# A change to a kernel

A Trainium2 kernel in raw Bass. Each change is traced through the code before it is run; then its result is given, and at the end why.

## The inputs

From the reference program:

~~~python
D_MODEL = 1024
BATCH = 1
SEQ = 1024
DEPTH = 1
PLE_DIM = 256
GDN_HEADS = 4
GDN_HEAD_DIM = 128
GDN_WIDTH = GDN_HEADS * GDN_HEAD_DIM
GDN_CONV = 4
GDN_CHUNK = 64
SB_HEADS = 8
SB_HEAD_DIM = 64
SB_WIDTH = SB_HEADS * SB_HEAD_DIM
SB_BLOCK = 128
D_MIX = GDN_WIDTH + SB_WIDTH
IN_COLS = 4 * GDN_WIDTH + 2 * GDN_HEADS + 3 * SB_WIDTH
N_GROUPS = 8
EXPERTS_PER_GROUP = 8
N_EXPERTS = N_GROUPS * EXPERTS_PER_GROUP
TOP_K = 2
D_EXPERT = D_MODEL // 4
MOE_BLOCK = 128
EPS = 1e-6
kernel_name = 'hybrid_gdn_stickbreak_hmoe_block'
_drawn_inputs = setup_inputs
def setup_inputs(seed: int = 0) -> dict:
    key = jax.random.key(seed)
    ks = jax.random.split(key, 22)
    f32 = jnp.float32
    def normal(k, shape, scale):
        return jax.random.normal(k, shape, f32) * scale
    def gain(k, shape):
        return 1.0 + 0.02 * jax.random.normal(k, shape, f32)
    return {
        'x': normal(ks[0], (BATCH, SEQ, D_MODEL), 1.0),
        'p': normal(ks[1], (DEPTH, BATCH, SEQ, PLE_DIM), 1.0),
        'ln_mix': gain(ks[2], (DEPTH, D_MODEL)),
        'w_in': normal(ks[3], (DEPTH, D_MODEL, IN_COLS), D_MODEL ** -0.5),
        'conv_w': normal(ks[4], (DEPTH, GDN_CONV, 3 * GDN_WIDTH), GDN_CONV ** -0.5),
        'a_log': jnp.log(jax.random.uniform(ks[5], (DEPTH, GDN_HEADS), f32, 1.0, 16.0)),
        'dt_bias': normal(ks[6], (DEPTH, GDN_HEADS), 0.1),
        'gdn_norm_w': gain(ks[7], (DEPTH, GDN_HEAD_DIM)),
        'sb_norm_w': gain(ks[8], (DEPTH, SB_HEAD_DIM)),
        'w_out': normal(ks[9], (DEPTH, D_MIX, D_MODEL), D_MIX ** -0.5),
        'ln_moe': gain(ks[10], (DEPTH, D_MODEL)),
        'w_router_group': normal(ks[11], (DEPTH, D_MODEL, N_GROUPS), D_MODEL ** -0.5),
        'b_router_group': normal(ks[12], (DEPTH, N_GROUPS), 0.01),
        'w_router_expert': normal(ks[13], (DEPTH, D_MODEL, N_EXPERTS), D_MODEL ** -0.5),
        'b_router_expert': normal(ks[14], (DEPTH, N_EXPERTS), 0.01),
        'w_expert_gate': normal(ks[15], (DEPTH, N_EXPERTS, D_MODEL, D_EXPERT), D_MODEL ** -0.5),
        'w_expert_up': normal(ks[16], (DEPTH, N_EXPERTS, D_MODEL, D_EXPERT), D_MODEL ** -0.5),
        'w_expert_down': normal(ks[17], (DEPTH, N_EXPERTS, D_EXPERT, D_MODEL), D_EXPERT ** -0.5),
        'ln_ple': gain(ks[18], (DEPTH, D_MODEL)),
        'w_ple_gate': normal(ks[19], (DEPTH, D_MODEL, D_MODEL), D_MODEL ** -0.5),
        'w_ple_proj': normal(ks[20], (DEPTH, PLE_DIM, D_MODEL), PLE_DIM ** -0.5),
        'ln_final': gain(ks[21], (D_MODEL,)),
    }
def setup_inputs(seed=0):
    import zlib
    import numpy as np
    out = dict(_drawn_inputs(seed))
    spreads = {}
    factors = {'a_log': 5.089,
     'dt_bias': 8.0,
     'gdn_norm_w': 5.471,
     'sb_norm_w': 3.176,
     'ln_moe': 3.077,
     'b_router_group': 6.598,
     'b_router_expert': 6.183,
     'ln_ple': 8.0,
     'ln_final': 2.748}
    for name, (base, spread) in spreads.items():
        noise = np.random.default_rng([zlib.crc32(name.encode()), seed]).standard_normal(out[name].shape)
        drawn = base * np.exp(spread * noise) if base else spread * noise
        out[name] = jnp.asarray(drawn.astype(out[name].dtype))
    for name, factor in factors.items():
        out[name] = (out[name] * factor).astype(out[name].dtype)
    return out
~~~

## The kernel

This version passes the check below. Parts that the changes do not touch are left out, as marked.

~~~python
import numpy as np
import concourse.bass as bass
from concourse import mybir
from contextlib import ExitStack
F32 = mybir.dt.float32
BF16 = mybir.dt.bfloat16
I32 = mybir.dt.int32
U32 = mybir.dt.uint32
ALU = mybir.AluOpType
ACT = mybir.ActivationFunctionType
AX = mybir.AxisListType
ds = bass.ds
P = 128
SEQ, D = 1024, 1024
NT = SEQ // P
KT = D // P
GH, GD, CONV = 4, 128, 4
GW = GH * GD
SH, SD = 8, 64
# ... lines 20 to 29 left out
NG, EPG, NE, DE, PLE = 8, 8, 64, 256, 256
EPS = 1e-6
# ... lines 32 to 44 left out
def stage_front(nc, A, S):
    x, w_in = A["x"], A["w_in"][0]
# ... lines 47 to 52 left out
    ident, v_sb, mx = S["ident"], S["v_sb"], S["mx"]
# ... lines 54 to 59 left out
    with ExitStack() as ctx:
        sb = lambda n, s, d=F32: ctx.enter_context(nc.sbuf_tensor(n, s, d))
        pb = lambda n, s, d=F32: ctx.enter_context(nc.psum_tensor(n, s, d))
        sems = []
        def sem(n):
            sems.append(nc.alloc_semaphore(n))
            return sems[-1]
# ... lines 67 to 71 left out
        y_sb = sb("y_sb", [P, 2, SEQ])
# ... lines 73 to 94 left out
        x_sb = mx
        z_sb = mx[:, 0:NT // 2, :].rearrange("p a (b n) -> p (a b) n", b=2)
        xn = [row_b[:, s].rearrange("p n m -> p (n m)")[:, 0:D] for s in range(2)]
# ... lines 98 to 129 left out
        with nc.Block() as block:
            @block.sync
            def _(sp):
# ... lines 133 to 212 left out
            def _(pe):
                def transposes(t):
                    pe.wait_ge(xn_done, t + 1)
                    if t >= 2:
                        pe.wait_ge(hT_done, t - 1)
                    for k in range(KT):
                        last = pe.transpose(pst[t % 2][:, k, :], xn[t % 2][:, k::KT], ident[:])
                    last.then_inc(tr_done, 1)
                def project(ct, half):
                    s = ct % 2
                    if half == 0:
                        pe.wait_ge(w_in_sem[s], 16 * (ct // 2 + 1))
                        if ct >= 2:
                            pe.wait_ge(ch_copied, ct - 1)
                    pe.wait_ge(hT_done, NT // 2 if ct == 0 and half == 0 else NT)
                    c = slice(half * 512, half * 512 + 512)
                    for k in range(KT):
                        last = pe.matmul(ps[s][:, c], w_ct[:, s, k, :], hT[:, k, c], start=k == 0, stop=k == KT - 1)
                    if half:
                        last.then_inc(ch_done, 1)
# ... lines 233 to 292 left out
            def _(act):
# ... lines 294 to 357 left out
            def _(dve):
# ... lines 359 to 384 left out
                step = [0]
# ... lines 386 to 469 left out
            def _(pool):
                pool.memset(neghalf[:], -0.5).then_inc(nh_done, 1)
                pool.wait_ge(nh_done, 1)
                for t in range(NT):
                    pool.wait_ge(ss_done, t + 1)
                    pool.tensor_scalar(rsx[:, t:t + 1], ssx[:, t:t + 1], 1.0 / D, EPS, ALU.mult, ALU.add).then_inc(ms_done, 1)
                    pool.wait_ge(ms_done, t + 1)
                    pool.tensor_tensor(rsx[:, t:t + 1], rsx[:, t:t + 1], neghalf[:], ALU.pow).then_inc(rs_done, 1)
                for c in range(NT):
                    hs = slice(c * GH, (c + 1) * GH)
                    pool.wait_ge(mat_done, c + 1)
                    pool.affine_select(out=decay_qk[:, hs], in_=decay_qk[:, hs], compare_op=ALU.is_ge, fill=0.0, base=0,
                                       pattern=[[0, GH], [1, P]], channel_multiplier=-1)
                    pool.affine_select(out=decay_kk[:, hs], in_=decay_kk[:, hs], compare_op=ALU.is_gt, fill=0.0, base=0,
                                       pattern=[[0, GH], [1, P]], channel_multiplier=-1).then_inc(sel_done, 1)
# ... lines 485 to 488 left out
def stage_mixers(nc, A, S):
    ident, masks, dmask = S["ident"], S["masks"], S["dmask"]
# ... lines 491 to 495 left out
    v_sb, mx, x_diag = S["v_sb"], S["mx"], S["x_diag"]
# ... lines 497 to 499 left out
    with ExitStack() as ctx:
        sb = lambda n, s, d=F32: ctx.enter_context(nc.sbuf_tensor(n, s, d))
        pb = lambda n, s, d=F32: ctx.enter_context(nc.psum_tensor(n, s, d))
        sem = lambda n: ctx.enter_context(nc.semaphore(n))
# ... lines 504 to 524 left out
        passed = sem("passed")
        pool_step = sem("pool_step")
        qk_done, vt_done, kt_done, xt_done, XT_ok = (sem(n) for n in ("qk_done", "vt_done", "kt_done", "xt_done", "XT_ok"))
# ... lines 528 to 544 left out
        with nc.Block() as block:
            @block.sync
            def _(sp):
# ... lines 548 to 573 left out
            def _(pe):
# ... lines 575 to 586 left out
                def transposes(i, k):
                    t, c0, c1 = STRIPS[k]
                    pe.wait_ge(w_done, i * NS + (k + 3))
                    pe.wait_ge(ev_done, i * NS + (k + 1))
                    for b in range((c1 - c0) // P):
                        last = pe.transpose(TB[k % 2][:, b * P:(b + 1) * P], wt[:, k % 3, b * P:(b + 1) * P], ident[:])
                    last.then_inc(tr_done, 1)
# ... lines 594 to 690 left out
            def _(act):
                flat = lambda x: x[:].rearrange("p h n -> p (h n)")
# ... lines 693 to 741 left out
            def _(dve):
# ... lines 743 to 831 left out
            def _(pool):
# ... lines 833 to 878 left out
def tiles_skewed(e, step):
    step(0, 0, 0, True, False)
    with e.Fori(0, NT // 2 - 1) as j:
        step(2 * j + 1, 1, j, False, False)
        step(2 * j + 2, 0, j + 1, False, False)
    step(NT - 1, 1, NT // 2 - 1, False, True)
def stage_output_projection(nc, A, S):
    ident, mx, lg_sb = (S[n] for n in ("ident", "mx", "lg_sb"))
# ... lines 887 to 892 left out
    with ExitStack() as ctx:
        sb = lambda n, s, d=F32: ctx.enter_context(nc.sbuf_tensor(n, s, d))
        pb = lambda n, s, d=F32: ctx.enter_context(nc.psum_tensor(n, s, d))
        sem = lambda n: ctx.enter_context(nc.semaphore(n))
        x_sb = sb("o_x", [P, 2, D])
        nh = sb("o_nh", [P, SH])
# ... lines 899 to 907 left out
        p_h = pb("p_h", [P, KT, P])
        p_x = pb("p_x", [P, 2, 512])
# ... lines 910 to 917 left out
        passed = sem("o_passed")
# ... lines 919 to 921 left out
        with nc.Block() as block:
            @block.sync
            def _(sp):
# ... lines 925 to 945 left out
            def _(pool):
# ... lines 947 to 960 left out
                def step(t, s, half_t, first, last):
                    if not last:
                        heads_rms(t + 1, 1 - s)
                    if first:
                        pool.wait_ge(gs_sum, 1)
                        pool.tensor_scalar(gss[:], gss[:], 1.0 / GD, EPS, ALU.mult, ALU.add).then_inc(gs_step, 1)
                        pool.wait_ge(gs_step, 1)
                        pool.tensor_tensor(gss[:], gss[:], nh[:, 0:GH], ALU.pow).then_inc(gs_ok, 1)
                    row_rms(t, s)
# ... lines 970 to 972 left out
            def _(act):
# ... lines 974 to 992 left out
                def step(t, s, half_t, first, last):
                    if not first:
                        if not last:
                            head_squares(t + 1, 1 - s, t)
                        h_copy(t - 1)
                    if not last:
                        copy_g(t + 1, 1 - s)
                        copy_s(t + 1, 1 - s)
                    h_squares(t, s)
# ... lines 1002 to 1010 left out
            def _(dve):
# ... lines 1012 to 1027 left out
                def biases(t):
                    dve.wait_ge(r_done, t + 1)
                    dve.tensor_tensor(lg_sb[:, ds(t, 1), :].rearrange("p a n -> p (a n)"), p_r[:], b_r[:], ALU.add).then_inc(lg_ok, 1)
                def gated_last():
                    g = row(NT - 1, slice(0, GW))
                    dve.wait_ge(gsq_ok, 1)
                    dve.tensor_reduce(gss[:], hsq[:, 0:GW].rearrange("p (h n) -> p h n", h=GH), AX.X, ALU.add).then_inc(gs_sum, 1)
                    dve.wait_ge(gs_ok, 1)
                    dve.tensor_tensor(g.rearrange("p (h n) -> p h n", h=GH), g.rearrange("p (h n) -> p h n", h=GH),
                                      gss[:].unsqueeze(2).to_broadcast([P, GH, GD]), ALU.mult).then_inc(gz_step, 1)
# ... lines 1038 to 1064 left out
            def _(pe):
# ... lines 1066 to 1078 left out
                def project(s, k0):
                    for half in range(2):
                        for k in range(k0, k0 + HK):
                            last = pe.matmul(p_x[:, half, :], mT[:, s, k, :], w_o[:, k, half * 512:half * 512 + 512],
                                             start=k == 0, stop=k == KT - 1)
                    if k0:
                        last.then_inc(mm_done, 1)
# ... lines 1086 to 1097 left out
                def step(t, s, half_t, first, last):
                    pe.wait_ge(gT_ok, t + 1)
                    if not first:
                        pe.wait_ge(x_ok, t)
                    project(s, 0)
                    if first:
                        turn_s(0, True)
                    else:
                        h_transposes(t - 1, 1 - s)
                    if not last:
                        if t == NT - 2:
                            pe.wait_ge(g_ok, 1)
                        turn_g(t + 1, False)
                        turn_s(t + 1, False)
                    pe.wait_ge(sT_ok, t + 1)
                    project(s, HK)
                    if not first:
                        route(t - 1)
# ... lines 1116 to 1122 left out
def stage_route(nc, A, S):
    lg, gates, onehot, rank, npass = (S[n] for n in ("lg_sb", "gates", "onehot", "rank", "npass"))
    with ExitStack() as ctx:
        sb = lambda n, s, d=F32: ctx.enter_context(nc.sbuf_tensor(n, s, d))
        pb = lambda n, s, d=F32: ctx.enter_context(nc.psum_tensor(n, s, d))
        sem = lambda n: ctx.enter_context(nc.semaphore(n))
# ... lines 1129 to 1137 left out
        before = sb("before", [P, P], BF16)
# ... lines 1139 to 1143 left out
        with nc.Block() as block:
            @block.gpsimd
            def _(pool):
                pool.iota(i8[:], pattern=[[1, NG]], base=-NG, channel_multiplier=0, allow_small_or_imprecise_dtypes=True).then_inc(g_ok, 1)
                pool.iota(i64[:], pattern=[[1, NE]], base=0, channel_multiplier=0, allow_small_or_imprecise_dtypes=True).then_inc(g_ok, 1)
                pool.memset(ones[:], 1.0).then_inc(g_ok, 1)
                pool.memset(before[:], 1.0).then_inc(g_ok, 1)
                pool.wait_ge(g_ok, 4)
                pool.affine_select(out=before[:], in_=before[:], compare_op=ALU.is_gt, fill=0.0, base=0,
                                   pattern=[[1, P]], channel_multiplier=-1).then_inc(g_ok, 1)
            @block.scalar
            def _(act):
                act.wait_ge(v, 2)
                act.activation(ge[:], gd[:], ACT.Exp).then_inc(a, 1)
                act.wait_ge(v, E2)
                act.activation(e2[:], m2[:], ACT.Exp).then_inc(a, 1)
            @block.vector
            def _(dve):
# ... lines 1162 to 1211 left out
            def _(pe):
                pe.wait_ge(v, HOT)
                pe.wait_ge(g_ok, 5)
                for t in range(NT):
                    pe.matmul(ps_rank[:, t, :], before[:], hot[:, t, :], start=True, stop=t == 0)
                    for u in range(t):
                        pe.matmul(ps_rank[:, t, :], ones[:], hot[:, u, :], start=False, stop=u == t - 1)
                for t in range(NT):
                    last = pe.matmul(ps_cnt[:], ones[:], hot[:, t, :], start=t == 0, stop=t == NT - 1)
                last.then_inc(pe_ok, 1)
E2, HOT = 14, 25
NPAIR = NE // 2
def load_gate_up(sp, A, S, x, s):
    dst = S["w_gu"][:, s].rearrange("p (e a n) -> p e a n", e=2, a=2)
    for e in range(2):
# ... lines 1227 to 1233 stand in the diff
    wdn = A["w_expert_down"][0].rearrange("e (p c) d -> e p (c d)", c=2)
    NP, NPS, NL = NPAIR, NPAIR // 2, NPAIR // 2 - 1
    with ExitStack() as ctx:
        sb = lambda n, s, d=F32: ctx.enter_context(nc.sbuf_tensor(n, s, d))
        pb = lambda n, s, d=F32: ctx.enter_context(nc.psum_tensor(n, s, d))
        sem = lambda n: ctx.enter_context(nc.semaphore(n))
# ... lines 1240 to 1247 stand in the diff
        token_at = sb("token_at", [P, 2], I32)
        row_at = sb("row_at", [P, 2], I32)
        xg = sb("xg", [P, 2, D])
        xT = sb("xT", [P, 2, KT, P])
        sg = sb("sg", [P, DE])
        hs = sb("hs", [P, DE])
        hT = sb("hTe", [P, 2, P])
        ys = sb("ys", [P, 2, D])
        p_x = pb("pe_x", [P, KT, P])
        p_y = pb("pe_y", [P, D])
# ... lines 1258 to 1264 stand in the diff
        pset, vset, token_ok, row_ok, ple_in = sem("e_pset"), sem("e_vset"), sem("token_ok"), sem("row_ok"), sem("ple_in")
        passed = sem("e_passed")
        hot_ok, tab_pe, tab_step, tab_ok = sem("hot_ok"), sem("tab_pe"), sem("tab_step"), sem("tab_ok")
        xt_done, xT_ok, gu_done, sg_ok, hs_ok, ht_done, hT_ok, y_done, ys_ok = (sem(n) for n in (
            "xt_done", "xT_ok", "gu_done", "sg_ok", "ehs_ok", "ht_done", "hTe_ok", "y_done", "ys_ok"))
        def pairs(e, first, body, last):
            first()
            with e.Fori(0, NL) as j:
# ... lines 1273 to 1275 left out
        def passes(e, one_pass):
            n = e.value_load(npass[0:1, 0:1], min_val=1, max_val=SEQ // CAP)
            with e.Fori(0, n) as b:
                one_pass(b)
            return n
        with nc.Block() as block:
            @block.sync
            def _(sp):
                def load_down(x, s):
                    for e in range(2):
                        sp.dma_start(w_d[:, s, e].rearrange("p c d -> p (c d)"),
                                     wdn[ds(x * 2 + e, 1)].rearrange("a p n -> p (a n)")).then_inc(dn_in[s], 16)
                load_down(0, 0)
                load_down(1, 1)
                def one_pass(b):
                    with sp.Fori(0, NL) as j:
                        for s in range(2):
                            x = (b * (NP - 2) + j * 2 + (2 + s)) % NP
                            sp.wait_ge(gu_done, b * NP + j * 2 + (s + 2))
                            load_gate_up(sp, A, S, x, s)
                            sp.wait_ge(y_done, b * NP + j * 2 + (s + 2))
# ... lines 1297 to 1304 stand in the diff
                          allow_small_or_imprecise_dtypes=True).then_inc(pset, 1)
                for k in range(2):
                    pool.iota(choice[:, 0, :, k], pattern=[[2 * P, NT]], base=k + 1, channel_multiplier=2,
                              allow_small_or_imprecise_dtypes=True).then_inc(pset, 1)
                    pool.iota(choice[:, 1, :, k], pattern=[[P, NT]], base=1, channel_multiplier=1,
                              allow_small_or_imprecise_dtypes=True).then_inc(pset, 1)
                pool.memset(xg[:], 0.0).then_inc(pset, 1)
                pool.memset(row_at[:], int(FAR)).then_inc(pset, 1)
                pool.memset(ys[:], 0.0).then_inc(pset, 1)
                pool.wait_ge(pset, 8)
                for s in range(2):
                    pool.indirect_dma_start(out=y_d, out_offset=bass.IndirectOffsetOnAxis(ap=row_at[:, s:s + 1].bitcast(U32), axis=0),
                                            in_=ys[:, s, :], in_offset=None,
                                            bounds_check=2 * SEQ - 1, oob_is_err=False).then_inc(y_out[s], 16)
                def gather(col, s, n):
                    pool.sem_inc(passed, 1)
                    pool.tensor_copy(token_at[:, s:s + 1], tab[:, 1, ds(col, 1)]).then_inc(token_ok, 1)
                    pool.wait_ge(token_ok, n + 1)
                    pool.sem_inc(passed, 1)
# ... lines 1324 to 1326 left out
                def scatter(col, s, n, nth):
                    pool.wait_ge(y_out[s], nth * 16 + 16)
                    pool.sem_inc(passed, 1)
                    pool.tensor_copy(row_at[:, s:s + 1], tab[:, 0, ds(col, 1)]).then_inc(row_ok, 1)
                    pool.wait_ge(row_ok, n + 1)
                    pool.wait_ge(ys_ok, n + 2)
                    pool.sem_inc(passed, 1)
                    pool.indirect_dma_start(out=y_d, out_offset=bass.IndirectOffsetOnAxis(ap=row_at[:, s:s + 1].bitcast(U32), axis=0),
                                            in_=ys[:, s, :], in_offset=None,
                                            bounds_check=2 * SEQ - 1, oob_is_err=False).then_inc(y_out[s], 16)
                def one_pass(b):
# ... lines 1338 to 1340 left out
                    pool.wait_ge(xt_done, b * NP + 1)
                    gather(column(0), 0, b * NP)
                    gather(column(1), 1, b * NP + 1)
                    def body(q, s, j, r):
                        pool.wait_ge(xt_done, b * NP + q + 1)
                        gather(column(q + 1), r, b * NP + q + 1)
                        scatter(column(q - 1), r, b * NP + q - 1, b * NPS + j)
                    def last():
# ... lines 1349 to 1357 stand in the diff
                    pe.wait_ge(xg_in[s], nth * 16 + 16)
                    pe.wait_ge(xT_ok, n + 1)
                    pe.sem_inc(passed, 1)
                    for k in range(KT):
                        last = pe.transpose(p_x[:, k, :], xg[:, s, k::KT], ident[:])
                    last.then_inc(xt_done, 1)
                def gate_up(s, n, loads):
                    wv = w_gu[:, s].rearrange("p (e a k f) -> p e a k f", e=2, a=2, k=KT)
                    pe.wait_ge(gu_in[s], loads * 64)
                    pe.wait_ge(xT_ok, n + 2)
# ... lines 1368 to 1372 left out
                    last.then_inc(gu_done, 1)
# ... lines 1374 to 1389 left out
                def one_pass(b):
# ... lines 1391 to 1407 left out
                    def last():
                        gate_up(1, n0 + (NP - 1), b * NL + NPS)
                        down(0, n0 + (NP - 2), b * NL + NPS)
                        hidden(n0 + (NP - 1))
                        down(1, n0 + (NP - 1), b * NL + NPS)
                    pairs(pe, first, body, last)
                pe.sem_inc(xt_done, 1)
                pe.sem_inc(gu_done, 1)
                pe.sem_inc(ht_done, 1)
# ... lines 1417 to 1422 stand in the diff
                    with act.Fori(0, NPS) as j:
                        for r in range(2):
                            n = b * NP + j * 2 + r
                            act.wait_ge(gu_done, n + 2)
                            act.wait_ge(hs_ok, n + 1)
                            act.activation(sg[:], p_gu[:, 0:DE], ACT.Silu).then_inc(sg_ok, 1)
                            act.wait_ge(ht_done, n + 2)
                            act.wait_ge(y_done, n + 1)
# ... lines 1431 to 1439 stand in the diff
                dve.sem_inc(hs_ok, 1)
                dve.sem_inc(ys_ok, 1)
                dve.wait_ge(pset, 8)
                for k in range(2):
                    for a in range(2):
                        dve.tensor_tensor(val[:, k, a], onehot[:, k], choice[:, a, :, k].unsqueeze(2).to_broadcast([P, NT, NE]),
                                          ALU.mult).then_inc(vset, 1)
                dve.wait_ge(vset, 4)
                def take(s, n):
                    dve.wait_ge(xt_done, n + 2)
                    dve.tensor_copy(xT[:, s], p_x[:]).then_inc(xT_ok, 1)
                def combine(n):
                    dve.wait_ge(sg_ok, n + 1)
                    dve.wait_ge(ht_done, n + 1)
                    dve.tensor_tensor(hs[:], sg[:], p_gu[:, DE:], ALU.mult).then_inc(hs_ok, 1)
                def give(s, n, nth):
                    dve.wait_ge(y_done, n + 2)
                    dve.wait_ge(y_out[s], nth * 16 + 16)
                    dve.tensor_copy(ys[:, s], p_y[:]).then_inc(ys_ok, 1)
                def table(b):
# ... lines 1460 to 1464 left out
                    dve.tensor_scalar(rank[:], rank[:], -float(CAP), None, ALU.add).then_inc(tab_step, 1)
                    dve.wait_ge(tab_pe, b + 1)
                    dve.tensor_scalar(empty[:], p_tab[:], 0.0, FAR, ALU.is_equal, ALU.mult).then_inc(tab_step, 1)
                    dve.wait_ge(tab_step, b * 3 + 2)
                    dve.scalar_tensor_tensor(tabf[:], p_tab[:], -1.0, empty[:], ALU.add, ALU.add).then_inc(tab_step, 1)
                    dve.wait_ge(tab_step, b * 3 + 3)
                    for s in range(2):
                        dve.wait_ge(y_out[s], b * (NPS * 16) + 16)
# ... lines 1473 to 1475 left out
                def one_pass(b):
# ... lines 1477 to 1479 left out
                    def first():
                        combine(n0)
                        take(1, n0 + 1)
                    def body(q, s, j, r):
                        combine(n0 + q)
                        give(r, n0 + q - 1, b * NPS + j)
                        take(r, n0 + q + 1)
                    def last():
                        combine(n0 + (NP - 1))
                        give(0, n0 + (NP - 2), b * NPS + NL)
# ... lines 1490 to 1682 stand in the diff
         "rows_d": dram("rows_d", [3 * TH, P]),
         "lb_d": dram("lb_d", [TH, NBLK, BS, BS]), "xb_d": dram("xb_d", [TH, NBLK, BS, BS]), "h_d": dram("h_d", [SEQ, D]), "y_d": dram("y_d", [2 * SEQ, D])}
    with ExitStack() as whole:
        def keep(stack, name, shape, dtype=F32):
            S[name] = stack.enter_context(nc.sbuf_tensor(name, shape, dtype))
        keep(whole, "ident", [P, P])
        keep(whole, "mx", [P, NT, D])
        late = whole.enter_context(ExitStack())
# ... lines 1691 to 1693 left out
        S["z_in"] = [late.enter_context(nc.semaphore(f"z_in{s}")) for s in range(2)]
        for name in ("wo_in", "nw_in", "wo_ok", "small_in"):
            S[name] = late.enter_context(nc.semaphore(name))
        with ExitStack() as mixing:
# ... lines 1698 to 1708 left out
            for name in ("chunk_in", "head_in"):
                S[name] = [mixing.enter_context(nc.semaphore(f"{name}{s}")) for s in range(2)]
            for name in ("mask_in", "dmask_in"):
                S[name] = mixing.enter_context(nc.semaphore(name))
# ... lines 1713 to 1716 left out
        S["w_g"] = S["w_gu"][:, 0].rearrange("p (k n) -> p k n", k=KT)
        S["gu_in"] = [whole.enter_context(nc.semaphore(f"gu_in{s}")) for s in range(2)]
        keep(whole, "lnp", [P, KT])
        with ExitStack() as moe:
            keep(moe, "onehot", [P, 2, NT, NE])
            keep(moe, "rank", [P, 2, NT])
            keep(moe, "npass", [P, 1], I32)
            keep(moe, "lg_sb", [P, NT, NG + NE])
# ... lines 1725 to 1732 stand in the diff
    nc = bacc.Bacc("TRN2", target_bir_lowering=False, num_devices=1)
    arrays, A = {}, {}
    for name, a in {**inputs, **shape_constants()}.items():
        a = np.ascontiguousarray(a)
        arrays[f"in_{name}"] = a
        A[name] = nc.dram_tensor(f"in_{name}", a.shape, mybir.dt.from_np(a.dtype), kind="ExternalInput").ap()
    A["out"] = nc.dram_tensor("out_0", (1, SEQ, D), F32, kind="ExternalOutput").ap()
# ... lines 1740 to 1742 left out
~~~

## The check

Each version is built for the chip and then run in the instruction-level simulator with its race detector on. The run must end, and the outputs must be finite and agree with the reference within bounds. A version can fail by a data race, a semaphore race, a deadlock, NaN or inf, wrong values, a read of memory that it has not written, or a refusal by the build. The simulator fills memory that was never written with NaN and refuses most reads of bytes that still belong to an earlier tile. The race detector takes semaphore waits and drains, with what follows from them, as order. Queue order serves between TensorE's matmuls and transposes, except in the row-tile case below; on another engine it does not order a compute instruction's write after an earlier compute instruction's read, whatever the distance. It also counts as data races, when nothing orders them, two engines on one PSUM bank and 32-partition quadrant, reads included; two matmuls from different row tiles of one tiling mode into one bank and quadrant; and two Pool instructions in which different Q7 cores both read or both write the same 16 partitions, the cores being counted from each operand's start partition. A wait on an engine's compute instruction covers its earlier compute instructions. Most reads of SBUF or PSUM bytes last written under another tensor's name are refused, padding included.

## Change 1, to the kernel above

~~~diff
--- before.py
+++ after.py
@@ -1227,7 +1227,8 @@
         for a, name in enumerate(("w_expert_gate", "w_expert_up")):
             w = A[name][0].rearrange("e (p k) f -> e p (k f)", k=KT)
             sp.dma_start(dst[:, e, a], w[ds(x * 2 + e, 1)].rearrange("a p n -> p (a n)")).then_inc(S["gu_in"][s], 16)
-def stage_experts(nc, A, S):
+EARLY = 5
+def stage_experts_and_embedding(nc, A, S):
     onehot, rank, npass, ident = S["onehot"], S["rank"], S["npass"], S["ident"]
     h_d, y_d, w_gu, gu_in = S["h_d"], S["y_d"], S["w_gu"], S["gu_in"]
     w_g, lnp = S["w_g"], S["lnp"]
@@ -1240,8 +1241,9 @@
         w_d = sb("w_d", [P, 2, 2, 2, D])
         slot_id = sb("slot_id", [P, P])
         choice = sb("choice", [P, 2, NT, 2])
-        val = sb("val", [P, 2, 2, NT, NE])
-        at_slot = sb("at_slot", [P, 2, NT, P])
+        wide_tab = sb("wide_tab", [P, 4 * D])
+        val = wide_tab[:, 0:2 * D].rearrange("p (k a t e) -> p k a t e", k=2, a=2, t=NT)
+        at_slot = wide_tab[:, 2 * D:].rearrange("p (k t n) -> p k t n", k=2, t=NT)
         empty = sb("empty", [P, 2, NE])
         tabf = sb("tabf", [P, 2, NE])
         tab = sb("tab", [P, 2, NP], I32)
@@ -1258,7 +1260,33 @@
         p_gu = pb("pe_gu", [P, 2 * DE])
         p_h4 = pb("pe_h", [P, 4, P])
         p_h = p_h4[:, 0:2, :]
-        p_tab = pb("p_tab", [P, 2, NE])
+        p_h2 = pb("pe_h2", [P, 4, P])
+        p_tab4 = pb("p_tab", [P, 512])
+        p_tab = p_tab4[:, 0:2 * NE].rearrange("p (a e) -> p a e", a=2)
+        PT = PLE // P
+        free = w_gu[:, 1]
+        w_p = free[:, 0:PT * D].rearrange("p (k n) -> p k n", k=PT)
+        p_all = free[:, 2 * D:4 * D].rearrange("p (t c) -> p t c", t=NT)
+        lnf, sq, gt = free[:, 4 * D:5 * D], free[:, 5 * D:6 * D], free[:, 6 * D:7 * D]
+        pT = free[:, 7 * D:7 * D + 2 * PLE].rearrange("p (s k n) -> p s k n", s=2, k=PT)
+        e_sb = w_d[:].rearrange("p s e c d -> p (s e c d)").rearrange("p (t d) -> p t d", t=NT)
+        y_sb = wide_tab[:].rearrange("p (s k n) -> p s k n", s=2, k=2)
+        xn, fT, o_sb = xg, xT, ys
+        p_e = [p_gu[:], p_tab4[:]]
+        p_t = [p_h, p_h2[:, 0:2, :]]
+        nh = sb("f_nh", [P, 1])
+        ss = sb("f_ss", [P, 2, 2])
+        gates, x_sb = S["gates"], S["mx"]
+        y_v = S["y_d"].rearrange("(t p k) n -> p t (k n)", p=P, k=2)
+        out_v = A["out"][0].rearrange("(t p) d -> p t d", p=P)
+        p_in, nh_ok = sem("f_p_in"), sem("f_nh_ok")
+        y_in, out_done = [sem("f_y_in0"), sem("f_y_in1")], [sem("out_done0"), sem("out_done1")]
+        pt_done, pT_ok, e_done, e_ok, wg_ok = (sem(n) for n in ("pt_done", "pT_ok", "e_done", "e_ok", "wg_ok"))
+        x2_step, x2_ok, s2_ok, r2_step, r2_ok, xn_ok, ft_done, fT_ok = (sem(n) for n in (
+            "x2_step", "x2_ok", "s2_ok", "r2_step", "r2_ok", "f_xn_ok", "f_xt_done", "f_xT_ok"))
+        g_done, gt_ok, ge_ok, x3_ok, s3_ok, r3_step, r3_ok, o_ok = (sem(n) for n in (
+            "g_done", "gt_ok", "ge_ok", "x3_ok", "s3_ok", "r3_step", "r3_ok", "o_ok"))
+        half = lambda x, h: x[:, h * 512:(h + 1) * 512]
         dn_in = [sem("dn_in0"), sem("dn_in1")]
         xg_in = [sem("xg_in0"), sem("xg_in1")]
         y_out = [sem("y_out0"), sem("y_out1")]
@@ -1297,8 +1325,26 @@
                             load_down(x, s)
                 n = passes(sp, one_pass)
                 sp.wait_ge(gu_done, n * NP)
+                sp.dma_start(lnp[:], A["ln_ple"][0].rearrange("(p k) -> p k", k=KT)).then_inc(ple_in, 16)
                 sp.dma_start(w_g, A["w_ple_gate"][0].rearrange("(p k) c -> p k c", k=KT)).then_inc(ple_in, 16)
-                sp.dma_start(lnp[:], A["ln_ple"][0].rearrange("(p k) -> p k", k=KT)).then_inc(ple_in, 16)
+                sp.wait_ge(gu_done, n * NP + 1)
+                sp.dma_start(p_all, A["p"][0, 0].rearrange("(t p) c -> p t c", p=P)).then_inc(p_in, 16)
+                sp.dma_start(w_p, A["w_ple_proj"][0].rearrange("(p k) c -> p k c", k=PT)).then_inc(p_in, 16)
+                sp.dma_start(lnf, A["ln_final"].unsqueeze(0).to_broadcast([P, D])).then_inc(p_in, 16)
+                def load_y(t):
+                    sp.dma_start(y_sb[:, t % 2].rearrange("p k n -> p (k n)"), y_v[:, t, :]).then_inc(y_in[t % 2], 16)
+                for s in range(2):
+                    sp.wait_ge(y_out[s], n * (NPS * 16) + 16)
+                load_y(0)
+                load_y(1)
+                for t in range(NT):
+                    if t + 2 < NT:
+                        sp.wait_ge(x2_ok, t + 1)
+                        load_y(t + 2)
+                    sp.wait_ge(o_ok, t + 1)
+                    sp.dma_start(out_v[:, t, :], o_sb[:, t % 2]).then_inc(out_done[t % 2], 16)
+                for s in range(2):
+                    sp.wait_ge(out_done[s], 16 * (NT // 2))
             @block.gpsimd
             def _(pool):
                 pool.iota(slot_id[:].rearrange("p (a n) -> p a n", a=2), pattern=[[0, 2], [1, CAP]], base=0, channel_multiplier=0,
@@ -1349,9 +1395,20 @@
                         scatter(column(NP - 2), 0, b * NP + (NP - 2), b * NPS + NL)
                         scatter(column(NP - 1), 1, b * NP + (NP - 1), b * NPS + NL)
                     pairs(pool, lambda: None, body, last)
-                n = passes(pool, one_pass)
-                for s in range(2):
-                    pool.wait_ge(y_out[s], n * (NPS * 16) + 16)
+                passes(pool, one_pass)
+                pool.memset(nh[:], -0.5).then_inc(nh_ok, 1)
+                pool.wait_ge(nh_ok, 1)
+                def rms(t, n, summed, mid, done):
+                    c = ss[:, t % 2, n:n + 1]
+                    pool.wait_ge(summed, t + 1)
+                    pool.tensor_scalar(c, c, 1.0 / D, EPS, ALU.mult, ALU.add).then_inc(mid, 1)
+                    pool.wait_ge(mid, t + 1)
+                    pool.tensor_tensor(c, c, nh[:], ALU.pow).then_inc(done, 1)
+                rms(0, 0, s2_ok, r2_step, r2_ok)
+                for t in range(NT):
+                    if t + 1 < NT:
+                        rms(t + 1, 0, s2_ok, r2_step, r2_ok)
+                    rms(t, 1, s3_ok, r3_step, r3_ok)
             @block.tensor
             def _(pe):
                 def tokens(s, n, nth):
@@ -1417,6 +1474,52 @@
                 pe.sem_inc(y_done, 1)
                 pe.wait_ge(pset, 8)
                 passes(pe, one_pass)
+                def turn_p(t):
+                    if t == 0:
+                        pe.wait_ge(p_in, 48)
+                    if t >= 2:
+                        pe.wait_ge(pT_ok, t - 1)
+                    for k in range(PT):
+                        last = pe.transpose(p_t[t % 2][:, k, :], p_all[:, t, k::PT], ident[:])
+                    last.then_inc(pt_done, 1)
+                def embed(t):
+                    pe.wait_ge(pT_ok, t + 1)
+                    for h in range(2):
+                        if t >= 1:
+                            pe.wait_ge(e_ok, 2 * t - 1 + h)
+                        for k in range(PT):
+                            last = pe.matmul(p_e[h], pT[:, t % 2, k, :], half(w_p[:, k, :], h), start=k == 0, stop=k == PT - 1)
+                        last.then_inc(e_done, 1)
+                def turn_x(t):
+                    pe.wait_ge(xn_ok, t + 1)
+                    if t >= 1:
+                        pe.wait_ge(fT_ok, t)
+                    for k in range(KT):
+                        last = pe.transpose(p_x[:, k, :], xn[:, t % 2, k::KT], ident[:])
+                    last.then_inc(ft_done, 1)
+                def gate(t, h):
+                    pe.wait_ge(fT_ok, t + 1)
+                    if t >= 1:
+                        pe.wait_ge(gt_ok, 2 * t - 1 + h)
+                    for k in range(KT):
+                        last = pe.matmul(half(p_y, h), fT[:, t % 2, k, :], half(w_g[:, k, :], h), start=k == 0, stop=k == KT - 1)
+                    last.then_inc(g_done, 1)
+                turn_p(0)
+                turn_p(1)
+                for t in range(EARLY):
+                    embed(t)
+                    turn_p(t + 2)
+                turn_x(0)
+                pe.wait_ge(wg_ok, KT)
+                for t in range(NT):
+                    gate(t, 0)
+                    if t + 1 < NT:
+                        turn_x(t + 1)
+                    gate(t, 1)
+                    if t + EARLY < NT:
+                        embed(t + EARLY)
+                    if t + EARLY + 2 < NT:
+                        turn_p(t + EARLY + 2)
             @block.scalar
             def _(act):
                 def one_pass(b):
@@ -1431,9 +1534,55 @@
                             act.activation(hT[:], p_h, ACT.Copy).then_inc(hT_ok, 1)
                 act.sem_inc(hT_ok, 1)
                 passes(act, one_pass)
+                flat = lambda x: x.rearrange("p k n -> p (k n)")
+                def copy_p(t):
+                    act.wait_ge(pt_done, t + 1)
+                    if t >= 2:
+                        act.wait_ge(e_done, 2 * t - 2)
+                    act.activation(flat(pT[:, t % 2]), flat(p_t[t % 2]), ACT.Copy).then_inc(pT_ok, 1)
+                def squares(t, n, summed):
+                    act.activation(sq, x_sb[:, t, :], ACT.Square, accum_out=ss[:, t % 2, n:n + 1]).then_inc(summed, 1)
+                def copy_x(t):
+                    act.wait_ge(ft_done, t + 1)
+                    act.activation(flat(fT[:, t % 2]), flat(p_x[:]), ACT.Copy).then_inc(fT_ok, 1)
+                def sigmoid(t, h):
+                    act.wait_ge(g_done, 2 * t + h + 1)
+                    if t >= 1:
+                        act.wait_ge(x3_ok, 2 * t - 1 + h)
+                    act.activation(half(gt, h), half(p_y, h), ACT.Sigmoid).then_inc(gt_ok, 1)
+                def first_squares(t):
+                    act.wait_ge(x2_ok, t + 1)
+                    if t >= 1:
+                        act.wait_ge(s2_ok, t)
+                    if t >= 2:
+                        act.wait_ge(s3_ok, t - 1)
+                        act.wait_ge(xn_ok, t - 1)
+                    squares(t, 0, s2_ok)
+                copy_p(0)
+                copy_p(1)
                 act.wait_ge(ple_in, 32)
                 for k in range(KT):
-                    act.activation(w_g[:, k, :], w_g[:, k, :], ACT.Copy, scale=lnp[:, k:k + 1])
+                    act.activation(w_g[:, k, :], w_g[:, k, :], ACT.Copy, scale=lnp[:, k:k + 1]).then_inc(wg_ok, 1)
+                    if k % 2 and k // 2 + 2 < EARLY + 2:
+                        copy_p(k // 2 + 2)
+                for t in range(KT // 2 + 2, EARLY + 2):
+                    copy_p(t)
+                first_squares(0)
+                copy_x(0)
+                for t in range(NT):
+                    if t + 1 < NT:
+                        first_squares(t + 1)
+                    sigmoid(t, 0)
+                    if t + 1 < NT:
+                        copy_x(t + 1)
+                    sigmoid(t, 1)
+                    if t + EARLY + 2 < NT:
+                        copy_p(t + EARLY + 2)
+                    act.wait_ge(x3_ok, 2 * t + 2)
+                    act.wait_ge(s2_ok, min(t + 2, NT))
+                    if t >= 2:
+                        act.wait_ge(o_ok, t - 1)
+                    squares(t, 1, s3_ok)
             @block.vector
             def _(dve):
                 dve.sem_inc(xT_ok, 1)
@@ -1490,193 +1639,47 @@
                         give(1, n0 + (NP - 1), b * NPS + NL)
                     pairs(dve, first, body, last)
                 passes(dve, one_pass)
-def stage_per_layer_embedding(nc, A, S):
-    ident, x_sb, gates, w_g = (S[n] for n in ("ident", "mx", "gates", "w_g"))
-    y_v = S["y_d"].rearrange("(t p k) n -> p t (k n)", p=P, k=2)
-    out_v = A["out"][0].rearrange("(t p) d -> p t d", p=P)
-    p_v = A["p"][0, 0].rearrange("(t p) c -> p t c", p=P)
-    PT = PLE // P
-    with ExitStack() as ctx:
-        sb = lambda n, s, d=F32: ctx.enter_context(nc.sbuf_tensor(n, s, d))
-        pb = lambda n, s, d=F32: ctx.enter_context(nc.psum_tensor(n, s, d))
-        sem = lambda n: ctx.enter_context(nc.semaphore(n))
-        w_p = sb("w_p", [P, PT, D])
-        lnf = sb("lnf", [P, D])
-        nh = sb("f_nh", [P, 1])
-        p_sb = sb("p_sb", [P, 2, PLE])
-        pT = sb("pT", [P, 2, PT, P])
-        y_sb = sb("y_sb7", [P, 2, 2, D])
-        sq = sb("f_sq", [P, D])
-        ss = sb("f_ss", [P, 2, 2])
-        xn = sb("f_xn", [P, 2, D])
-        xT = sb("f_xT", [P, 2, KT, P])
-        gt = sb("f_gt", [P, D])
-        o_sb = sb("o_sb", [P, 2, D])
-        p_x = pb("f_px", [P, KT, P])
-        p_g = pb("f_pg", [P, D])
-        p_e = pb("f_pe", [P, D])
-        p_p = pb("f_pp", [P, PT, P])
-        passed = sem("f_passed")
-        w_in, wp_in, nh_ok = sem("f_w_in"), sem("f_wp_in"), sem("f_nh_ok")
-        p_in = [sem("f_p_in0"), sem("f_p_in1")]
-        y_in, out_done = [sem("f_y_in0"), sem("f_y_in1")], [sem("out_done0"), sem("out_done1")]
-        x2_step, x2_ok, s2_ok, r2_step, r2_ok, xn_ok, xt_done, xT_ok = (sem(n) for n in (
-            "x2_step", "x2_ok", "s2_ok", "r2_step", "r2_ok", "f_xn_ok", "f_xt_done", "f_xT_ok"))
-        pt_done, pT_ok, g_done, e_done, gt_ok, ge_ok, x3_ok, s3_ok, r3_step, r3_ok, o_ok = (sem(n) for n in (
-            "pt_done", "pT_ok", "g_done", "e_done", "gt_ok", "ge_ok", "x3_ok", "s3_ok", "r3_step", "r3_ok", "o_ok"))
-        xrow = lambda t: x_sb[:, ds(t, 1), :].rearrange("p a n -> p (a n)")
-        with nc.Block() as block:
-            @block.sync
-            def _(sp):
-                def load_y(t, s):
-                    sp.dma_start(y_sb[:, s].rearrange("p k n -> p (k n)"), y_v[:, ds(t, 1), :].rearrange("p a n -> p (a n)")).then_inc(y_in[s], 16)
-                    sp.dma_start(p_sb[:, s], p_v[:, ds(t, 1), :].rearrange("p a n -> p (a n)")).then_inc(p_in[s], 16)
-                load_y(0, 0)
-                sp.dma_start(w_p[:], A["w_ple_proj"][0].rearrange("(p k) c -> p k c", k=PT)).then_inc(wp_in, 16)
-                sp.dma_start(lnf[:], A["ln_final"].unsqueeze(0).to_broadcast([P, D])).then_inc(w_in, 16)
-                load_y(1, 1)
-                sp.sem_inc(out_done[0], 16)
-                sp.sem_inc(out_done[1], 16)
-                def store(t, s):
-                    sp.wait_ge(o_ok, t + 1)
-                    sp.dma_start(out_v[:, ds(t, 1), :].rearrange("p a n -> p (a n)"), o_sb[:, s]).then_inc(out_done[s], 16)
-                with sp.Fori(0, NT // 2 - 1) as j:
-                    for s in range(2):
-                        sp.wait_ge(x2_ok, 2 * j + s + 1)
-                        sp.wait_ge(pt_done, 2 * j + s + 1)
-                        load_y(2 * j + s + 2, s)
-                        store(2 * j + s, s)
-                for s in range(2):
-                    store(NT - 2 + s, s)
-                for s in range(2):
-                    sp.wait_ge(out_done[s], 16 * (NT // 2 + 1))
-            @block.gpsimd
-            def _(pool):
-                pool.memset(nh[:], -0.5).then_inc(nh_ok, 1)
-                pool.wait_ge(nh_ok, 1)
-                def rms(t, s, n, summed, mid, done):
-                    c = ss[:, s, n:n + 1]
-                    pool.wait_ge(summed, t + 1)
-                    pool.sem_inc(passed, 1)
-                    pool.tensor_scalar(c, c, 1.0 / D, EPS, ALU.mult, ALU.add).then_inc(mid, 1)
-                    pool.wait_ge(mid, t + 1)
-                    pool.tensor_tensor(c, c, nh[:], ALU.pow).then_inc(done, 1)
-                rms(0, 0, 0, s2_ok, r2_step, r2_ok)
-                with pool.Fori(0, NT // 2 - 1) as j:
-                    for s in range(2):
-                        rms(2 * j + s + 1, 1 - s, 0, s2_ok, r2_step, r2_ok)
-                        rms(2 * j + s, s, 1, s3_ok, r3_step, r3_ok)
-                rms(NT - 1, 1, 0, s2_ok, r2_step, r2_ok)
-                rms(NT - 2, 0, 1, s3_ok, r3_step, r3_ok)
-                rms(NT - 1, 1, 1, s3_ok, r3_step, r3_ok)
-            @block.scalar
-            def _(act):
-                def before(t, s, first):
-                    act.wait_ge(x2_ok, t + 1)
-                    if not first:
-                        act.wait_ge(s2_ok, t)
-                    act.sem_inc(passed, 1)
-                    act.activation(sq[:], xrow(t), ACT.Square, accum_out=ss[:, s, 0:1]).then_inc(s2_ok, 1)
-                    act.wait_ge(pt_done, t + 1)
-                    act.activation(pT[:, s].rearrange("p k n -> p (k n)"), p_p[:].rearrange("p k n -> p (k n)"), ACT.Copy).then_inc(pT_ok, 1)
-                    act.wait_ge(xt_done, t + 1)
-                    act.activation(xT[:, s].rearrange("p k n -> p (k n)"), p_x[:].rearrange("p k n -> p (k n)"), ACT.Copy).then_inc(xT_ok, 1)
-                def after(t, s, first):
-                    act.wait_ge(g_done, t + 1)
-                    if not first:
-                        act.wait_ge(x3_ok, t)
-                    act.activation(gt[:], p_g[:], ACT.Sigmoid).then_inc(gt_ok, 1)
-                    act.wait_ge(x3_ok, t + 1)
-                    act.wait_ge(s2_ok, NT if isinstance(t, int) and t == NT - 1 else t + 2)
-                    act.sem_inc(passed, 1)
-                    act.activation(sq[:], xrow(t), ACT.Square, accum_out=ss[:, s, 1:2]).then_inc(s3_ok, 1)
-                def step(t, s, half_t, first, last):
-                    if not last:
-                        before_next(t, s)
-                    after(t, s, first)
-                def before_next(t, s):
-                    if not (isinstance(t, int) and t == 0):
-                        act.wait_ge(s3_ok, t)
-                    before(t + 1, 1 - s, False)
-                before(0, 0, True)
-                tiles_skewed(act, step)
-            @block.vector
-            def _(dve):
-                def combine(t, s, nth):
-                    dve.wait_ge(y_in[s], nth * 16 + 16)
-                    dve.scalar_tensor_tensor(xrow(t), y_sb[:, s, 0], gates[:, 0, ds(t, 1)], xrow(t), ALU.mult, ALU.add).then_inc(x2_step, 1)
+                def take_e(t):
+                    for h in range(2):
+                        dve.wait_ge(e_done, 2 * t + h + 1)
+                        dve.tensor_copy(half(e_sb[:, t, :], h), p_e[h]).then_inc(e_ok, 1)
+                def mix(t):
+                    dve.wait_ge(y_in[t % 2], 16 * (t // 2 + 1))
+                    dve.scalar_tensor_tensor(x_sb[:, t, :], y_sb[:, t % 2, 0], gates[:, 0, t:t + 1], x_sb[:, t, :], ALU.mult, ALU.add).then_inc(x2_step, 1)
                     dve.wait_ge(x2_step, t + 1)
-                    dve.scalar_tensor_tensor(xrow(t), y_sb[:, s, 1], gates[:, 1, ds(t, 1)], xrow(t), ALU.mult, ALU.add).then_inc(x2_ok, 1)
+                    dve.scalar_tensor_tensor(x_sb[:, t, :], y_sb[:, t % 2, 1], gates[:, 1, t:t + 1], x_sb[:, t, :], ALU.mult, ALU.add).then_inc(x2_ok, 1)
+                def norm(t):
                     dve.wait_ge(r2_ok, t + 1)
-                    if not (isinstance(t, int) and t < 2):
-                        dve.wait_ge(xt_done, t - 1)
-                    dve.tensor_scalar(xn[:, s], xrow(t), ss[:, s, 0:1], None, ALU.mult).then_inc(xn_ok, 1)
-                def embed(t, s):
-                    dve.wait_ge(gt_ok, t + 1)
-                    dve.wait_ge(e_done, t + 1)
-                    dve.tensor_tensor(gt[:], gt[:], p_e[:], ALU.mult).then_inc(ge_ok, 1)
-                    dve.wait_ge(ge_ok, t + 1)
-                    dve.tensor_tensor(xrow(t), xrow(t), gt[:], ALU.add).then_inc(x3_ok, 1)
-                def finish(t, s, nth):
+                    if t >= 2:
+                        dve.wait_ge(ft_done, t - 1)
+                    dve.tensor_scalar(xn[:, t % 2], x_sb[:, t, :], ss[:, t % 2, 0:1], None, ALU.mult).then_inc(xn_ok, 1)
+                def add_e(t):
+                    for h in range(2):
+                        dve.wait_ge(gt_ok, 2 * t + h + 1)
+                        dve.wait_ge(e_ok, 2 * t + h + 1)
+                        dve.tensor_tensor(half(gt, h), half(gt, h), half(e_sb[:, t, :], h), ALU.mult).then_inc(ge_ok, 1)
+                        dve.wait_ge(ge_ok, 2 * t + h + 1)
+                        dve.tensor_tensor(half(x_sb[:, t, :], h), half(x_sb[:, t, :], h), half(gt, h), ALU.add).then_inc(x3_ok, 1)
+                def finish(t):
                     dve.wait_ge(r3_ok, t + 1)
-                    dve.wait_ge(out_done[s], nth * 16 + 16)
-                    dve.scalar_tensor_tensor(o_sb[:, s], xrow(t), ss[:, s, 1:2], lnf[:], ALU.mult, ALU.mult).then_inc(o_ok, 1)
-                dve.wait_ge(w_in, 16)
-                combine(0, 0, 0)
-                combine(1, 1, 0)
-                embed(0, 0)
-                with dve.Fori(0, NT // 2 - 1) as j:
-                    combine(2 * j + 2, 0, j + 1)
-                    finish(2 * j, 0, j)
-                    embed(2 * j + 1, 1)
-                    combine(2 * j + 3, 1, j + 1)
-                    finish(2 * j + 1, 1, j)
-                    embed(2 * j + 2, 0)
-                finish(NT - 2, 0, NT // 2 - 1)
-                embed(NT - 1, 1)
-                finish(NT - 1, 1, NT // 2 - 1)
-            @block.tensor
-            def _(pe):
-                def transposes(t, s, first, nth):
-                    pe.wait_ge(p_in[s], nth * 16 + 16)
-                    if not first:
-                        pe.wait_ge(pT_ok, t)
-                    for k in range(PT):
-                        last = pe.transpose(p_p[:, k, :], p_sb[:, s, k::PT], ident[:])
-                    last.then_inc(pt_done, 1)
-                    pe.wait_ge(xn_ok, t + 1)
-                    if not first:
-                        pe.wait_ge(xT_ok, t)
-                    for k in range(KT):
-                        last = pe.transpose(p_x[:, k, :], xn[:, s, k::KT], ident[:])
-                    last.then_inc(xt_done, 1)
-                def gate(t, s, half):
-                    c = slice(half * 512, half * 512 + 512)
-                    for k in range(KT):
-                        last = pe.matmul(p_g[:, c], xT[:, s, k, :], w_g[:, k, c], start=k == 0, stop=k == KT - 1)
-                    if half:
-                        last.then_inc(g_done, 1)
-                def project(t, s):
-                    for half in range(2):
-                        c = slice(half * 512, half * 512 + 512)
-                        for k in range(PT):
-                            last = pe.matmul(p_e[:, c], pT[:, s, k, :], w_p[:, k, c], start=k == 0, stop=k == PT - 1)
-                    last.then_inc(e_done, 1)
-                def step(t, s, half_t, first, last):
-                    pe.wait_ge(xT_ok, t + 1)
-                    pe.wait_ge(pT_ok, t + 1)
-                    if not first:
-                        pe.wait_ge(gt_ok, t)
-                    gate(t, s, 0)
-                    if not last:
-                        transposes(t + 1, 1 - s, False, half_t + s)
-                    gate(t, s, 1)
-                    if not first:
-                        pe.wait_ge(ge_ok, t)
-                    project(t, s)
-                pe.wait_ge(wp_in, 16)
-                transposes(0, 0, True, 0)
-                tiles_skewed(pe, step)
+                    if t >= 2:
+                        dve.wait_ge(out_done[t % 2], 16 * (t // 2))
+                    dve.scalar_tensor_tensor(o_sb[:, t % 2], x_sb[:, t, :], ss[:, t % 2, 1:2], lnf, ALU.mult, ALU.mult).then_inc(o_ok, 1)
+                for t in range(EARLY - 1):
+                    take_e(t)
+                mix(0)
+                norm(0)
+                take_e(EARLY - 1)
+                mix(1)
+                norm(1)
+                for t in range(NT):
+                    add_e(t)
+                    if t + EARLY < NT:
+                        take_e(t + EARLY)
+                    if t + 2 < NT:
+                        mix(t + 2)
+                        norm(t + 2)
+                    finish(t)
 def build_program(nc, A):
     dram = lambda n, s: nc.dram_tensor(n, s, F32, kind="Internal").ap()
     S = {"qkv_d": dram("qkv_d", [3 * GW, SEQ]), "sqk_d": dram("sqk_d", [2 * SW, SEQ]), "z_d": dram("z_d", [SEQ, GW]),
@@ -1725,8 +1728,7 @@
             stage_output_projection(nc, A, S)
             late.close()
             stage_route(nc, A, S)
-            stage_experts(nc, A, S)
-        stage_per_layer_embedding(nc, A, S)
+            stage_experts_and_embedding(nc, A, S)
 def kernel(**inputs):
     import concourse.bacc as bacc
     from concourse.bass_utils import run_bass_kernel_spmd
~~~

### Trace

1. Hunks in order.
- `EARLY = 5`; the embedding stage joins the experts stage.
- `val` and `at_slot` become views of `wide_tab` (`[P, 4*D]`).
- `pe_h2` is new PSUM; `p_tab` becomes a view of `p_tab4`. Views are laid over `w_gu` slot 1, `w_d`, `wide_tab`, `xg`, `xT`, `ys`. `nh`, `ss` and about 25 semaphores are new here.
- SP: `lnp` and `w_g` loads swapped; loads of `p_all`, `w_p`, `lnf`, y tiles; output stores.
- Pool: final `y_out` waits move to SP; `rms` unrolled.
- PE: `turn_p`, `embed`, `turn_x`, `gate`.
- ACT: `copy_p`, `squares`, `copy_x`, `sigmoid`; `wg_ok` increments.
- DVE: `take_e`, `mix`, `norm`, `add_e`, `finish`.
- The old stage and its call go.

2. Do the sizes fit? PSUM: `pe_x` 2 banks, `pe_y` 2, `pe_gu` 1, `pe_h` 1, `pe_h2` 1, `p_tab` 1, which is the 8 of the Trainium skill's PSUM page. `wide_tab` is 4096 words, the old `val` 2048 plus `at_slot` 2048. In `free` (8192 words) the ranges are 0:2D, 2D:4D, then D each for `lnf`, `sq`, `gt`, then 512 words of `pT`, ending at 7680. `e_sb` takes 8 x D, exactly `w_d`. All views keep the underlying tensor's name, so the name rule is not met. SBUF growth is `nh` and `ss`, a few bytes.

3. Are the old contents of `w_gu` finished? `gu_done` starts at 1, so `gu_done >= n*NP` leaves only the final slot-1 `gate_up`; slot 0 is free for `w_g`. `gu_done >= n*NP + 1` frees slot 1 before `p_all`, `w_p`, `lnf`. The weight DMAs were awaited by PE (`pe.wait_ge(gu_in[s], loads * 64)`). ACT's `pT`, `sq`, `gt` writes follow `pt_done`, after all of PE's expert work. `ple_in` 32 and `p_in` 48 are the full sums of two and three DMAs, so their order is immaterial.

4. Can the y loads overtake scatters or overwrite `val`? Pool dropped its waits, but SP runs `sp.wait_ge(y_out[s], n * (NPS * 16) + 16)` for both slots before `load_y(0)`: one initial scatter plus n*NPS per slot, the full total. Each scatter in the passes follows `ys_ok`, hence DVE's `give` and PE's matmuls, hence the table matmuls over `val` and `at_slot`. DRAM rows and `wide_tab` are both ordered. `ys` as `o_sb`: `finish(0)` follows `mix(0)`, which waits on `y_in`, issued after those SP waits.

5. Are the reused PSUM banks quiet at takeover?
- `p_h`: `turn_p(0)` follows the last `down`, which must have `hT` from ACT's copy of `p_h`; the exact wait in `down` is left out.
- `p_gu`: `embed(0)` waits `pT_ok >= 1`, which covers the last Silu on ACT. DVE's last `combine` raises `hs_ok`, whose result `hidden(n0 + (NP - 1))` consumes; its wait is left out as well.
- `p_tab4`: DVE's table reads precede the whole pass.
- `p_x` and `p_y`: `turn_x(0)` waits `xn_ok >= 1`, and DVE's `norm(0)` comes after the last `take` and `give`.

6. Do the steady-state bank counts match? `embed(t)` half h waits `e_ok >= 2t-1+h`, the count after `take_e(t-1)` half h: t=1 gives 1 and 2, t=7 gives 13 and 14. `turn_p(t)` waits `pT_ok >= t-1`, which is `copy_p(t-2)` in the same bank. `gate(t,h)` waits `gt_ok >= 2t-1+h`, the previous sigmoid of that half. `turn_x(t)` waits `fT_ok >= t`. No pair of engines meets on a bank: halves of `p_y` and the two `p_e` are whole 2 KiB banks.

7. SBUF double buffers. `copy_p(t)` waits `e_done >= 2t-2`, both halves of `embed(t-2)`. `copy_x(t+1)` overwrites `fT[(t+1)%2]` after `turn_x(t+1)`, issued after `gate(t-1,1)`; the PE increment covers earlier PE work. `norm(t)` waits `ft_done >= t-1`, `turn_x(t-2)`. `sigmoid(t,h)` waits `x3_ok >= 2t-1+h`, DVE's last use of that half of `gt`. `finish(t)` waits `out_done[t%2] >= 16*(t//2)`: t=2 needs 16, t=7 needs 48; stores total 64 at the end. `load_y(t+2)` follows `x2_ok >= t+1`, so no two loads share a `y_in` in flight.

8. Is ACT's `sq` written twice without order? The sequence is squares(0,0), (1,0), (0,1), (2,0), (1,1), and so on. (1,0) waits `s2_ok >= 1`; (0,1) waits `s2_ok >= 2`; (2,0) waits `s3_ok >= 1`; (7,1) waits `s2_ok >= 8` by `min(t + 2, NT)`. Each predecessor is covered. The `ss` columns: column 0 is rewritten after `xn_ok >= t-1`, column 1 after `o_ok >= t-1`, the DVE readers two tiles back. Pool's in-place steps wait on `mid`.

9. DVE hazards on the same engine. `mix` waits `x2_step` between its writes. `norm` is behind `r2_ok`, through ACT from `x2_ok`. `add_e` overwrites `x_sb` tile t after `gt_ok`, reached through gate, `fT_ok`, `turn_x` and `xn_ok`, so `norm`'s read is done; ACT's square is behind `r2_ok`. `finish` reads behind `r3_ok`, from `x3_ok`. `lnf` arrives by `p_in`, awaited by PE and passed on by `e_done`. The `e_sb` write over `w_d` waits `e_done`, after the last `down`.

10. Does the prologue deadlock? PE needs `embed(0..4)` and `turn_p` up to 6. ACT copies 0, 1, then 2, 3, 4, 5 after k = 1, 3, 5, 7, then 6. `embed(4)` needs `e_ok` 8, given by DVE's `take_e(0..3)` before `mix(0)`. `copy_p(6)` needs `e_done` 10 and `pt_done` 7, both reachable without `take_e(4)`. Then `first_squares(0)`, `rms(0,0)`, `norm(0)`, `turn_x(0)`, `copy_x(0)`. `take_e(4)` and `mix(1)` then free `first_squares(1)`, `rms(1,0)` and `norm(1)`.

11. Trip t=0: `gate(0,0)`, `turn_x(1)`, `gate(0,1)`, `embed(5)` with `e_ok` 9 and 10 from `take_e(4)`, `turn_p(7)`; ACT's `copy_p(7)` needs `pt_done` 8 and `e_done` 12, both given. `add_e(0)` yields `x3_ok` 2. DVE's `mix(2)` needs `load_y(2)`, which SP issued before waiting `o_ok >= 1`. `norm(2)` needs `rms(2,0)`, after Pool's `rms(0,1)`; ACT gives `s3_ok` 1 and then, after `mix(2)`, `s2_ok` 3. `finish(0)` follows.

12. Trip t=2: ACT's tail waits `o_ok >= 1`, already given by `finish(0)`; `embed(7)` needs `pT_ok` 8 from trip 0 and `e_ok` 14 from `take_e(6)` in DVE's trip 1. Trip t=7: no look-ahead remains; Pool runs `rms(7,1)`, `finish(7)` waits `out_done[1] >= 48`. No cycle.

13. Values and legality. `p_all[:, t, k::PT]` pairs column 2p+k with `w_p` row `(p k)`; `xn` with `k::KT` pairs with `w_g` and `lnp` in the same order. PE waits `wg_ok >= 8`, all scaled slices. Pool touches only SBUF, and DMA only SBUF and DRAM. The removed `passed` increments had no waiter in the printed lines, and the new waits carry plain integers in unrolled code.

14. Forecast. The riskiest access is the y load over `wide_tab` and the scattered `y_d`, closed by SP's two `y_out` waits; next is `embed` taking over `p_gu`, closed by `pT_ok` and `hs_ok`. No fault was found, so a pass is forecast; the remaining doubt is in left-out lines.

Verdict before the run: it passes the check (chance of passing: 88 in 100).

### Result

The version passed the check. It also gave the right result on a Trainium2 chip.

## Why change 1 passed

A near version failed with a data race:

~~~text
PsumBankConflict: PSUM bank conflict (core 0): Activation READ(pe_h) and the earlier PE WRITE(pe_h) both use PSUM bank 5, partitions 0-31, and nothing orders them: the earlier instruction is PE instruction #3332 and engine Activation is only synchronized with PE instructions through #3330.
Prior Instruction I-5609 :  PE Matmult out=[dt.float32@pe_h_set+384:[[512, 128], [1, 128]]] in=[dt.float32@ident_set:[[128, 128], [1, 128]], dt.float32@w_gu_set+10497:[[16384, 128], [2, 128]]] start_tensor_calc=True stop_tensor_calc=True is_transpose=True tile_size=(128, 128) tile_position=(0, 0)  update:S[pt_done]++1
[cut]
~~~

From that version to this one:

~~~diff
--- before.py
+++ after.py
@@ -1261,4 +1261,5 @@
         p_h4 = pb("pe_h", [P, 4, P])
         p_h = p_h4[:, 0:2, :]
+        p_h2 = pb("pe_h2", [P, 4, P])
         p_tab4 = pb("p_tab", [P, 512])
         p_tab = p_tab4[:, 0:2 * NE].rearrange("p (a e) -> p a e", a=2)
@@ -1273,4 +1274,5 @@
         xn, fT, o_sb = xg, xT, ys
         p_e = [p_gu[:], p_tab4[:]]
+        p_t = [p_h, p_h2[:, 0:2, :]]
         nh = sb("f_nh", [P, 1])
         ss = sb("f_ss", [P, 2, 2])
@@ -1479,5 +1481,5 @@
                         pe.wait_ge(pT_ok, t - 1)
                     for k in range(PT):
-                        last = pe.transpose(p_h4[:, t % 2 * PT + k, :], p_all[:, t, k::PT], ident[:])
+                        last = pe.transpose(p_t[t % 2][:, k, :], p_all[:, t, k::PT], ident[:])
                     last.then_inc(pt_done, 1)
                 def embed(t):
@@ -1538,5 +1540,5 @@
                     if t >= 2:
                         act.wait_ge(e_done, 2 * t - 2)
-                    act.activation(flat(pT[:, t % 2]), flat(p_h4[:, t % 2 * PT:t % 2 * PT + PT, :]), ACT.Copy).then_inc(pT_ok, 1)
+                    act.activation(flat(pT[:, t % 2]), flat(p_t[t % 2]), ACT.Copy).then_inc(pT_ok, 1)
                 def squares(t, n, summed):
                     act.activation(sq, x_sb[:, t, :], ACT.Square, accum_out=ss[:, t % 2, n:n + 1]).then_inc(summed, 1)
~~~

The tightest spot is the overlap of PE's `turn_p(1)` with ACT's `copy_p(0)`. For ACT, `turn_p` waits only by `pe.wait_ge(pT_ok, t - 1)`, and only from t = 2, so in the prologue `turn_p(t)` may run beside `copy_p(t-1)`. What keeps that legal is `p_t = [p_h, p_h2[:, 0:2, :]]`. Consecutive tiles use two tensors, each a full 2 KiB bank (4 x 128 x 4 bytes), and the wait covers `copy_p(t-2)`, the last reader of the same bank.

The near version put both slots in `p_h4`, one bank. Its message names a PE transpose writing `pe_h` at +384, slot 3, which `t % 2 * PT + k` gives for t = 1, k = 1. The source offset agrees: 8192 + 2048 + 256 + 1 = 10497. The Activation read is likely `copy_p(0)`: it knows PE only through #3330, likely the last transpose of `turn_p(0)`, and the write is #3332. The columns are disjoint, yet the bank and partitions 0-31 are shared.

The deciding rule is in the message and the check's text, and the Trainium skill's PSUM page agrees: two engines on one bank and quadrant must be ordered, reads included, whatever the addresses. That page measures such overlap as a hardware error with wrong data; the near version on a chip is not run.

The trace in hindsight. The forecast was right. Step 6 decided it: "`turn_p(t)` waits `pT_ok >= t-1`, which is `copy_p(t-2)` in the same bank", with step 2 counting `pe_h` and `pe_h2` as separate banks, 8 in all. Step 14 ranked the y load and `p_gu` as riskier and did not name this spot.

One clause of step 13 is false: not all the new waits carry plain integers. SP's `sp.wait_ge(gu_done, n * NP + 1)` and `sp.wait_ge(y_out[s], n * (NPS * 16) + 16)` use `n`, which `passes` loads at run time. This does no harm, since the version before had waits of the same form on SP and Pool.

Step 8 gives a thin reason for (7,1): its direct predecessor is (6,1), and `x3_ok >= 16` orders it, because `finish(6)`, behind `r3_ok`, precedes `add_e(7)` on DVE.

Step 5 rested on left-out waits in `down` and `hidden`; the pass shows that the simulator found no conflict there. The deadlock doubts of steps 10 to 12 are settled too.

To carry over. When a change double-buffers PSUM between a TensorE writer and a ScalarE reader, check that the two slots lie in different banks or different 32-partition quadrants, or that the accesses of the two engines are ordered, for instance by the writer waiting for the reader of the other slot too; disjoint columns of one bank and quadrant are not enough.
